# A change to a kernel

A Trainium2 kernel in raw Bass. Each change is traced through the code before it is run; then its result is given, and at the end why.

## The inputs

From the reference program:

~~~python
D_MODEL = 1024
BATCH = 1
SEQ = 256
DEPTH = 1
D_MIX = D_MODEL
D_MLSTM = D_MIX // 2
D_DIFF = D_MIX - D_MLSTM
ML_HEADS = 4
ML_HD = D_MLSTM // ML_HEADS
CONV_W = 4
CHUNK = 128
DA_HEADS = 4
DA_VD = D_DIFF // DA_HEADS
DA_QD = DA_VD // 2
Q_BLOCK = 128
REL_BUCKETS = 32
REL_MAX_DIST = 128
N_GROUPS = 4
EXP_PER_GROUP = 8
N_EXPERTS = N_GROUPS * EXP_PER_GROUP
TOP_K_FINE = 2
D_FF_EXP = 512
EPS = 1e-6
SUBLN_EPS = 1e-5
IN_COLS = 3 * D_MLSTM + 3 * D_DIFF
DEPTH_2 = 2
SSD_D_INNER = D_MODEL
SSD_HEADDIM = 64
SSD_HEADS = SSD_D_INNER // SSD_HEADDIM
SSD_GROUPS = 2
SSD_HPG = SSD_HEADS // SSD_GROUPS
SSD_STATE = 128
SSD_CONV = 4
SSD_CHUNK = 128
SSD_CONV_DIM = SSD_D_INNER + 2 * SSD_GROUPS * SSD_STATE
RET_HEADS = 4
RET_QK_DIM = 128
RET_HEAD_V = D_MODEL // RET_HEADS
RET_CHUNK = 128
ROPE_BASE = 10000.0
ATT_Q_HEADS = 16
ATT_KV_HEADS = 2
ATT_GROUP = ATT_Q_HEADS // ATT_KV_HEADS
ATT_HEAD_DIM = D_MODEL // ATT_Q_HEADS
WINDOW = 128
ATT_BLOCK = 128
N_BRANCH = 3
D_FF = 2816
def setup_inputs(seed=0):
    out = dict(first_inputs(seed))
    for name, value in second_inputs(seed + 1).items():
        if name != "x":
            out[name + "_2"] = value
    return out
def setup_inputs(seed=0):
    import zlib
    import numpy as np
    out = dict(_drawn_inputs(seed))
    spreads = {}
    factors = {'b_rg': 2.87, 'attn_sinks_2': 6.082}
    for name, (base, spread) in spreads.items():
        noise = np.random.default_rng([zlib.crc32(name.encode()), seed]).standard_normal(out[name].shape)
        drawn = base * np.exp(spread * noise) if base else spread * noise
        out[name] = __import__('jax').numpy.asarray(drawn.astype(out[name].dtype))
    for name, factor in factors.items():
        out[name] = (out[name] * factor).astype(out[name].dtype)
    return out
~~~

## The kernel

This version passes the check below. Parts that the changes do not touch are left out, as marked.

~~~python
from contextlib import ExitStack, contextmanager
import math
import concourse.bass as bass
import numpy as np
from concourse import mybir
P = 128
T = 256
TT = T // P
D = 1024
KT = D // P
UNIT = 2048
SLOTS = 6
# ... lines 13 to 15 left out
EXPERTS = 32
# ... lines 17 to 19 left out
CAP = 32
PASSES = T // CAP
QUAD = 4
QUADS = EXPERTS // QUAD
LAM_INIT = 0.8 - 0.6 * math.exp(-0.3 * 0)
EPS = 1e-6
# ... lines 26 to 34 left out
ATT_D = 64
# ... lines 36 to 57 left out
LAYER = [("gpre1", KT), ("gmix", KT), ("gpre2", KT), ("convw", CONV_T * 4), ("convb", CONV_T), ("wdt", KT * 16),
         ("gssd", KT), ("gret", KT), ("bgate", 3 * KT), ("dtbias", 1), ("alog", 1), ("dskip", KT), ("sinks", ATT_H)]
def offsets(table):
    out, at = {}, 0
# ... lines 62 to 71 left out
        assert name not in where, name
# ... lines 73 to 111 left out
WIDE = ([(1, 2), (1, 3)] + [(2, i) for i in range(4)], [(1, i) for i in range(4)] + [(2, i) for i in range(3)])
# ... lines 113 to 150 left out
MID_SPLIT = (("z.0", "zT", "xbc.3"), ("z.1", "ro", "rkT.1"), ("z.2", "columns", "dt"), ("z.3", "xdt", "xbc.4"),
# ... lines 152 to 200 left out
        (b, use), (of, held_use) = self.where[job], self.where[held]
# ... lines 202 to 219 left out
        return max(j for j, of in enumerate(self.slots) if of == s)
# ... lines 221 to 237 left out
class Flags:
    def __init__(self, make, prefix, per, l=None, before={}):
        self.make, self.prefix, self.per, self.l, self.before = make, prefix, per, l, before
        self.sems, self.raised, self.asked = {}, {}, {}
    def sem(self, name):
        if name not in self.sems:
            self.sems[name] = self.make(f"{self.prefix}{name}")
        return self.sems[name]
    def __getitem__(self, name):
        self.raised[name] = self.raised.get(name, 0) + 1
        return self.sem(name)
    def at(self, name, k=1):
        self.asked[name] = max(k, self.asked.get(name, 0))
        n = k + self.before.get(name, 0)
        assert n > 0, name
        return self.sem(name), (n if self.l is None else self.l * self.per.get(name, 1) + n)
# ... lines 254 to 258 left out
class Progress:
# ... lines 260 to 266 left out
    def sem(self, name):
        if name not in self.loads:
            self.loads[name] = self.make(name)
        return self.loads[name]
    def __getitem__(self, name):
        engine = self.where[name][0]
        self.raised[engine].append(name)
        return self.sems[engine]
    def at(self, name, k=1):
        engine, counts = self.where[name]
        return self.sems[engine], counts[k - 1]
    def settle(self):
        for engine, names in self.flat.items():
            assert self.raised[engine] == names, (engine, self.raised[engine])
class Chain:
    def __init__(self, engine, sem, base=0, per=0, l=None):
        self.engine, self.sem, self.base, self.per, self.l, self.n = engine, sem, base, per, l, 0
    def __call__(self, ins):
        self.n += 1
        n = self.base + self.n
        ins.then_inc(self.sem, 1)
        self.engine.wait_ge(self.sem, n if self.l is None else self.l * self.per + n)
# ... lines 289 to 292 left out
def split(ap, n):
    return ap.rearrange("p (n b) -> p n b", n=n)
class Memory:
    def __init__(self, area):
        self.area, self.at, self.high = area, 0, 0
    def take(self, n):
        ap = self.area[:, self.at:self.at + n]
        self.at += n
        self.high = max(self.high, self.at)
        return ap
def square_sums(act, x, scratch, sums, landed, flag):
    for t in range(TT):
        act.wait_ge(landed[t], 16)
        act.activation(scratch[:, t, :], x[:, t, :], ACT.Square, scale=D ** -0.5, accum_out=sums[:, t:t + 1]).then_inc(flag(), 1)
def root_of_mean(pool, step, out, eps, minus_half, flag):
    step(pool.tensor_tensor(out, out, eps, ALU.add))
    pool.tensor_tensor(out, out, minus_half, ALU.pow).then_inc(flag, 1)
def inverse_root(pool, step, out, sums, minus_half, width, eps, flag):
    step(pool.tensor_scalar(out, sums, 1.0 / width, eps, ALU.mult, ALU.add))
    pool.tensor_tensor(out, out, minus_half, ALU.pow).then_inc(flag, 1)
def turn_rows(pe, B, names, ps, src, ident, F, f):
    for t in range(TT):
        pe.wait_ge(*F.at(f"{f}.xn", t + 1))
# ... lines 316 to 364 left out
    at = BLOCKS[block].index(u) * UNIT
# ... lines 366 to 370 left out
        before = U.before(i)
# ... lines 372 to 377 left out
        if after_first is not None and i in after_first:
            after_first[i]()
def first_scalar(act, step, m, ps, B, U, F):
    square_sums(act, m.x, m.xn, m.ss, [F.sem(f"x_in{t}") for t in range(TT)], lambda: F["n1.ss"])
    act.wait_ge(F.sem("const_in"), 16)
# ... lines 383 to 429 left out
    act.activation(m.em, m.gcol[:, 8:16], ACT.Exp, scale=-1.0).then_inc(F["em"], 1)
# ... lines 431 to 435 left out
    for t in range(TT):
        for h in range(H1):
            for c in range(2):
# ... lines 439 to 441 left out
                act.activation(s, s, ACT.Exp, bias=m.dmax[:, n:n + 1],
                               accum_out=m.dsum[:, n:n + 1]).then_inc(F["ds_exp"], 1)
# ... lines 444 to 449 left out
    act.activation(m.hsq, m.hm, ACT.Square).then_inc(F["h_sq"], 1)
    def gate(i):
        job = f"z.{i}"
        act.wait_ge(*B.filled(job))
        act.activation(m.ez[:, 2 * i:2 * i + 2, :], split(ps[B.bank(job)][:], 2), ACT.Tanh, scale=0.5).then_inc(B.free(job), 1)
    def whole(c, scale):
        act.activation(m.yhi_first_r[:, c, :], m.yT[:, c, :], ACT.Copy, scale=scale).then_inc(F["y_hi"], 1)
# ... lines 457 to 460 left out
    act.activation(m.dsq, m.yd, ACT.Square).then_inc(F["d_sq"], 1)
# ... lines 462 to 477 left out
    act.activation(m.junk, m.x[:, 0, :], ACT.Square, scale=D ** -0.5, accum_out=m.ss[:, 0:1]).then_inc(F["n2.ss"], 1)
# ... lines 479 to 481 left out
    act.wait_ge(*F.at("n2.ss"))
    act.activation(m.junk, m.x[:, 1, :], ACT.Square, scale=D ** -0.5, accum_out=m.ss[:, 1:2]).then_inc(F["n2.ss"], 1)
    act.wait_ge(*F.at("lg_max"))
    for t in range(TT):
        act.activation(m.r.eg[:, t, :], m.r.lg[:, t, 0:4], ACT.Exp, bias=m.r.nmg[:, t:t + 1],
                       accum_out=m.r.sg[:, t:t + 1]).then_inc(F["lg_exp"], 1)
# ... lines 488 to 494 left out
        ins = copy(dst, bank, ACT.Copy) if odd else copy(dst, bank)
        ins.then_inc(F[flag] if flag else B.free(job), 1)
def first_pool(pool, step, m, B, F):
    step(pool.memset(m.half, -0.5))
    for t in range(TT):
        pool.wait_ge(*F.at("n1.ss", t + 1))
        inverse_root(pool, step, m.ss[:, t:t + 1], m.ss[:, t:t + 1], m.half[:, 0:1], 1, EPS, F["n1.rstd"])
    pool.wait_ge(F.sem("const_in"), 16)
# ... lines 503 to 506 left out
    for t in range(TT):
        pool.wait_ge(*F.at("n2.ss", t + 1))
        root_of_mean_of(pool, step, m, m.ss, t, F["n2.rstd"])
def first_vector(dve, step, m, ps, B, U, F, M):
# ... lines 511 to 514 left out
    for t in range(TT):
        dve.wait_ge(F.sem(f"x_in{t}"), 16)
        dve.wait_ge(*F.at("n1.rstd", t + 1))
        dve.tensor_scalar(m.xn[:, t, :], m.x[:, t, :], m.ss[:, t:t + 1], None, ALU.mult).then_inc(F["n1.xn"], 1)
# ... lines 519 to 523 left out
    dve.wait_ge(F.sem("const_in"), 16)
# ... lines 525 to 530 left out
    dve.wait_ge(F.sem("params"), 16)
# ... lines 532 to 584 left out
    scale = 64 ** -0.5
# ... lines 586 to 629 left out
        ins = dve.tensor_copy(m.den[:, heads], num[:, :, P])
# ... lines 631 to 687 left out
    def added(t):
# ... lines 689 to 697 left out
    def normal_rows(t):
        for n in range(2):
            dve.wait_ge(*B.drained(f"out.{n}.{t}"))
        dve.wait_ge(*F.at("n2.rstd", t + 1))
        dve.tensor_scalar(m.xn[:, t, :], m.x[:, t, :], m.ss[:, t:t + 1], None, ALU.mult).then_inc(F["n2.xn"], 1)
    normal_rows(0)
    dve.wait_ge(*F.at("n2.rstd", 2))
# ... lines 705 to 712 left out
        ins = dve.scalar_tensor_tensor(out=out, in0=padded[:, j:j + T], scalar=w[:, j:j + 1], in1=out,
                                       op0=ALU.mult, op1=ALU.add)
# ... lines 715 to 719 left out
        ins = dve.scalar_tensor_tensor(out=out, in0=padded[:, j:j + T], scalar=w[:, j:j + 1], in1=out,
                                       op0=ALU.mult, op1=ALU.add)
# ... lines 722 to 730 left out
    step(dve.tensor_reduce(stat, x, AX.X, ALU.add, negate=True))
    step(dve.tensor_scalar(stat, stat, 1.0 / width, None, ALU.mult))
    dve.tensor_tensor(x, x, bc(stat, list(x.shape)), ALU.add).then_inc(flag, 1)
def first_tensor(pe, m, ps, B, U, F):
    ident = m.c["ident"]
    ring = m.ring
    pe.wait_ge(F.sem("const_in"), 16)
# ... lines 738 to 768 left out
    pe.wait_ge(F.sem("params"), 16)
# ... lines 770 to 788 left out
        at = GATE_TILE * (k % 2)
# ... lines 790 to 796 left out
    for half, row in enumerate((m.frow[0], m.frow[5])):
# ... lines 798 to 809 left out
    for h in range(H1):
        for c in range(2):
            half = slice(c * 64, c * 64 + 64)
# ... lines 813 to 816 left out
    for hp in range(2):
        for c in range(2):
            B.claim(pe, f"ds1.{hp}.{c}")
        for k in range(2):
            for c in range(2):
                job, half, h = f"ds1.{hp}.{c}", slice(c * 64, c * 64 + 64), 2 * hp + k
# ... lines 823 to 898 left out
    for half in range(2):
        pe.wait_ge(*F.at("y_lo", half + 1))
# ... lines 901 to 951 left out
    for _ in range(n):
# ... lines 953 to 957 left out
    bank, chosen, before, ones = ps[B.bank("rank")], m.r.chosen, m.c["before"], m.c["ones"][:, 0:P]
# ... lines 959 to 970 left out
def route_vector(dve, step, m, ps, B, F, M, meanwhile):
# ... lines 972 to 974 left out
        ins = dve.scalar_tensor_tensor(out=r.lg[:, t, :], in0=ps[B.bank("route")][:, t * 36:(t + 1) * 36],
                                       scalar=m.ss[:, t:t + 1], in1=m.p["broute"], op0=ALU.mult, op1=ALU.add)
# ... lines 977 to 1003 left out
    step(dve.tensor_scalar(r.ranks[:, :, 0:EXPERTS], r.rank, m.c["first"][:, 0:1], None, ALU.subtract))
    moe_select(dve, m, m.sel, 0).then_inc(M["sel"], 1)
    for t in range(TT):
        ins = dve.tensor_tensor(r.ranks[:, t, EXPERTS:PASSES * EXPERTS].rearrange("p (q e) -> p q e", q=PASSES - 1),
                                r.rank[:, t, :].unsqueeze(1).to_broadcast([P, PASSES - 1, EXPERTS]),
                                bc(m.c["first"][:, 1:], [P, PASSES - 1, EXPERTS]), ALU.subtract)
    step(ins)
    dve.wait_ge(*B.drained("rank"))
    step(dve.tensor_tensor(r.over, bc(r.most, [P, PASSES]), m.c["first"], ALU.is_ge))
    step(dve.tensor_reduce(r.passes, r.over, AX.X, ALU.add))
    dve.tensor_scalar(r.turns_i, r.passes, float(QUADS), None, ALU.mult).then_inc(F["passes"], 1)
# ... lines 1015 to 1030 left out
        ins = dve.tensor_copy(r.gates[:, t, EXPERTS:].rearrange("p (q e) -> p q e", q=PASSES - 1),
                              r.gates[:, t, 0:EXPERTS].unsqueeze(1).to_broadcast([P, PASSES - 1, EXPERTS]))
# ... lines 1033 to 1041 left out
assert sorted(u for block in BLOCKS for u in block) == list(range(LOADS))
# ... lines 1043 to 1063 left out
    at = turn * QUAD
# ... lines 1065 to 1067 left out
        ins = dve.tensor_tensor(o[:, t], m.c["slot"].rearrange("p (e s) -> p e s", e=QUAD),
                                bc(cols[:, t, :], [P, QUAD, CAP]), ALU.is_equal)
# ... lines 1070 to 1073 left out
def added_since(n):
    return n + 3
# ... lines 1076 to 1078 left out
def moe_vector(dve, m, ps, M):
    r = m.r
    turns = dve.value_load(r.turns_i[0:1, 0:1], min_val=QUADS, max_val=QUADS * PASSES)
    with dve.Fori(0, turns) as i:
# ... lines 1083 to 1098 left out
        for q in range(4):
# ... lines 1100 to 1102 left out
            dve.tensor_tensor(xs, xs, ps[(SUM, TURN)[q % 2]][:], ALU.add).then_inc(M["added"], 1)
# ... lines 1104 to 1107 left out
def moe_scalar(act, m, ps, M):
    raise_ahead(act, M, "scalar")
    turns = act.value_load(m.r.turns_i[0:1, 0:1], min_val=QUADS, max_val=QUADS * PASSES)
# ... lines 1111 to 1131 left out
def moe_tensor(pe, m, ps, F, M, landed):
# ... lines 1133 to 1135 left out
    pe.wait_ge(*F.at("n2.xn", 2))
    moe_gather(pe, m, ps, M)
    pe.wait_ge(*F.at("passes"))
    turns = pe.value_load(m.r.turns_i[0:1, 0:1], min_val=QUADS, max_val=QUADS * PASSES)
# ... lines 1140 to 1144 left out
    with pe.Fori(0, turns) as i:
        pe.wait_ge(M["hidden"], since(i))
        for first, bank in ((0, GATE), (UP_UNIT, UP)):
# ... lines 1148 to 1156 left out
        pe.wait_ge(M["added"], added_since(i * 4))
# ... lines 1158 to 1169 left out
        def sums(n):
            pe.wait_ge(M["rows"], since(i * 2 + n + 1))
            for t in range(TT):
                if n == 1:
                    pe.wait_ge(M["added"], added_since(i * 4 + t + 1))
# ... lines 1175 to 1186 left out
def moe_loads(sp, m, B, U, F, M, landed, experts):
# ... lines 1188 to 1226 left out
    sp.wait_ge(*F.at("n2.ss", 2))
# ... lines 1228 to 1232 left out
    turns = sp.value_load(m.r.turns_i[0:1, 0:1], min_val=QUADS, max_val=QUADS * PASSES)
# ... lines 1234 to 1281 left out
def wide_end(pe, B, ps, jobs, parts, both, first):
    for c, job in enumerate(jobs):
# ... lines 1284 to 1286 left out
        if len(both[0].shape) == 4:
            halves = bank.rearrange("p (h t n) -> p h t n", h=2, t=TT)
        else:
            halves = split(bank, 2)
# ... lines 1291 to 1332 left out
def ffn_tensor(pe, m, ps, B, U, F, f):
# ... lines 1334 to 1348 left out
    def out_matmuls(parts, kk, n, t):
        job = f"{f}.out.{n}.{t}"
        turns = passes_of([x[:, kk, t * P:(t + 1) * P] for x in (m.hid_r, m.hidlo_r)],
# ... lines 1352 to 1377 left out
def ffn_scalar(act, step, m, ps, B, U, F, f, gain, next_unit, next_columns, written=None):
# ... lines 1379 to 1429 left out
def bridge_scalar(act, m, ps, B, F, f, next_columns, written=None):
    for n, t in OUT_ORDER:
        job = f"{f}.out.{n}.{t}"
        act.wait_ge(*B.filled(job))
        act.activation(m.xn[:, t, n * 512:(n + 1) * 512], ps[B.bank(job)][:], ACT.Square, scale=D ** -0.5,
                       accum_out=m.halves[:, n, t:t + 1]).then_inc(F[f"{f}.pss"], 1)
        if n == 1 and written is None:
# ... lines 1437 to 1439 left out
            act.activation(m.xn[:, t, :], m.x[:, t, :], ACT.Square, scale=D ** -0.5,
                           accum_out=m.ss[:, t:t + 1]).then_inc(F[f"{f}.ss"], 1)
def ffn_vector(dve, step, m, ps, B, U, F, f, gain, post, next_unit, next_columns, post_landed=None, written=None):
# ... lines 1443 to 1474 left out
def ffn_columns_vector(dve, m, ps, B, F, f, gain, t):
    for i in (0, 2):
        job, c = f"{f}.n.{i}", slice(2 * i, 2 * i + 2)
        dve.wait_ge(*turned(B, F, f, i, t))
        dve.tensor_tensor(m.hfull[:, c, t * P:(t + 1) * P], half_of(ps, B, job, t), bc(gain[:, c], [P, 2, P]),
                          ALU.mult).then_inc(F["whole"] if t == 0 else B.free(job), 1)
def ffn_parts_vector(dve, m, F, f):
    for t in range(TT):
        tokens = slice(t * P, (t + 1) * P)
# ... lines 1484 to 1487 left out
def bridge_vector(dve, m, ps, B, F, f, post, weight, next_columns, written=None):
    def scaled(t):
        dve.wait_ge(*F.at(f"{f}.rstd", t + 1))
        dve.tensor_scalar(m.xn[:, t, :], m.x[:, t, :], m.ss[:, t:t + 1], None, ALU.mult).then_inc(F[f"{f}.xn"], 1)
    for n, t in OUT_ORDER:
        job = f"{f}.out.{n}.{t}"
        c = slice(n * 512, (n + 1) * 512)
# ... lines 1495 to 1499 left out
        dve.scalar_tensor_tensor(out=m.xn[:, t, c], in0=ps[B.bank(job)][:], scalar=weight, in1=post[:, c],
                                 op0=ALU.mult, op1=ALU.mult).then_inc(B.free(job), 1)
        if n == 1:
            for half in range(2):
                dve.wait_ge(*B.drained(f"{f}.out.{half}.{t}"))
            dve.wait_ge(*F.at(f"{f}.prstd", t + 1))
            for of, lo, hi in PIECES if written is not None else ((t, 0, D),):
                if of == t:
                    dve.scalar_tensor_tensor(out=m.x[:, t, lo:hi], in0=m.xn[:, t, lo:hi], scalar=m.pr[:, t:t + 1],
# ... lines 1509 to 1512 left out
def root_of_mean_of(pool, step, m, out, t, flag):
    step(pool.tensor_tensor(out[:, t:t + 1], out[:, t:t + 1], m.c["eps"][:, 0:1], ALU.add))
    pool.tensor_tensor(out[:, t:t + 1], out[:, t:t + 1], m.half[:, 0:1], ALU.pow).then_inc(flag, 1)
def bridge_pool(pool, step, m, F, f, last=False):
    for t in range(TT):
        pool.wait_ge(*squared(F, f, 0, t))
        step(pool.tensor_tensor(m.pr[:, t:t + 1], m.halves[:, 0, t:t + 1], m.c["eps"][:, 0:1], ALU.add))
        pool.wait_ge(*squared(F, f, 1, t))
        step(pool.tensor_tensor(m.pr[:, t:t + 1], m.pr[:, t:t + 1], m.halves[:, 1, t:t + 1], ALU.add))
        pool.tensor_tensor(m.pr[:, t:t + 1], m.pr[:, t:t + 1], m.half[:, 0:1], ALU.pow).then_inc(F[f"{f}.prstd"], 1)
        if not last:
            pool.wait_ge(*F.at(f"{f}.ss", t + 1))
            root_of_mean_of(pool, step, m, m.ss, t, F[f"{f}.rstd"])
def layer_pool(pool, m, B, F, step, load_gain, load_next, last):
    bridge_pool(pool, step, m, F, "f1")
    pool.wait_ge(*F.at("o_var"))
    root_of_mean(pool, step, m.ov, m.c["eps"], m.half[:, 0:8], F["o_rstd"])
# ... lines 1530 to 1532 left out
    for i in range(4):
        pool.wait_ge(*B.drained(f"f2.n.{i}"))
    load_next()
    bridge_pool(pool, step, m, F, "f2", last)
CONV_PARTS = ((0, 8), (8, CONV_T))
def mix_tensor(pe, m, ps, B, U, F):
# ... lines 1539 to 1645 left out
    for half, row in enumerate((m.drow[0], m.drow[1])):
        for t in range(TT):
            o = (half * 2 + t) * 16
# ... lines 1649 to 1732 left out
    def scores(t, groups):
        per, keys = (4, P) if t == 0 else (2, T)
        for g in groups:
            for kv in range(2):
                B.claim(pe, f"as.{t}.{kv}.{g}")
            for k in range(per):
                for kv in range(2):
                    job, half = f"as.{t}.{kv}.{g}", slice(kv * 64, kv * 64 + 64)
                    mm = pe.matmul(ps[B.bank(job)][:, k * keys:(k + 1) * keys],
                                   m.aq[half, per * g + k, t * P:(t + 1) * P], m.akv[half, 0:keys], start=True, stop=True)
# ... lines 1743 to 1811 left out
def mid_unit_scalar(act, m, B, U, F, j):
    name, _, read = MID_SPLIT[j]
# ... lines 1814 to 1816 left out
def mix_columns_scalar(act, m, ps, B, F, t):
    for i in range(4):
        act.wait_ge(*turned(B, F, "mx", i, t))
        bank = half_of(ps, B, f"mx.n.{i}", t)
        for k in range(2):
            kk = 2 * i + k
            ins = act.activation(m.mh_r[:, t, kk, :], bank[:, k, :], ACT.Copy, scale=m.lp["gmix"][:, kk:kk + 1])
        ins.then_inc(F["mx.hi"], 1)
def mix_scalar(act, step, m, ps, B, U, F, next_unit, next_columns):
# ... lines 1826 to 1850 left out
    for i in range(6):
# ... lines 1852 to 1860 left out
        for n in (2 * i, 2 * i + 1):
            ins = act.activation(m.xc[:, n, :], m.xpad[:, n, 0:T], ACT.Identity, bias=lp["convb"][:, n:n + 1],
                                 scale=lp["convw"][:, 4 * n:4 * n + 1])
# ... lines 1864 to 1877 left out
    step(act.activation(m.drow[2][0:16, :], m.drow[2][0:16, :], ACT.Exp, scale=-1.0))
# ... lines 1879 to 1890 left out
    for t in range(TT):
        for i in range(2):
            job = f"ro.{t}.{i}"
            act.wait_ge(*B.filled(job))
            for k in range(2):
                n = t * RET_H + 2 * i + k
                ins = act.activation(m.roh[:, n, :], ps[B.bank(job)][:, k * T:(k + 1) * T], ACT.Copy,
                                     accum_out=m.ov[:, n:n + 1])
# ... lines 1899 to 1902 left out
    act.activation(m.omean, m.ov, ACT.Copy, scale=-1.0 / T).then_inc(F["o_mean"], 1)
    step(act.activation(m.oshift, m.ov, ACT.Copy, scale=-T ** -1.5))
    for n in range(TT * RET_H):
        ins = act.activation(m.osqh[:, n, :], m.roh[:, n, :], ACT.Square, scale=T ** -0.5, bias=m.oshift[:, n:n + 1],
                             accum_out=m.ov[:, n:n + 1])
# ... lines 1908 to 1916 left out
    def queries(i):
        job = f"aq.{i}"
        act.wait_ge(*B.filled(job))
        act.activation(m.aq[:, 2 * i:2 * i + 2, :], split(ps[B.bank(job)][:], 2), ACT.Copy,
                       scale=ATT_D ** -0.5).then_inc(B.free(job), 1)
# ... lines 1922 to 1929 left out
    for n in range(TT * RET_H):
        ins = act.activation(m.rgh[:, n, :], m.rgh[:, n, :], ACT.Copy, scale=m.ov[:, n:n + 1])
# ... lines 1932 to 1943 left out
    def gate(b, i):
        job = f"g.{b}.{i}"
        if is_wide("g", b, i):
            for k in range(2):
# ... lines 1948 to 1950 left out
                ins = act.activation(z, z, ACT.Tanh, bias=m.hbg[:, n:n + 1], scale=0.5)
# ... lines 1952 to 1958 left out
        for k in range(2):
            n = b * KT + 2 * i + k
            ins = act.activation(gates_of(m, i)[:, k, :], ps[B.bank(job)][:, k * T:(k + 1) * T], ACT.Tanh,
                                 bias=m.hbg[:, n:n + 1], scale=0.5)
# ... lines 1963 to 1965 left out
    for i in range(4):
        job = f"rT.{i}"
        act.wait_ge(*B.filled(job))
        for k in range(2):
            n = 2 * i + k
            ins = act.activation(m.yret[:, n, :], ps[B.bank(job)][:, k * T:(k + 1) * T], ACT.Copy,
                                 scale=lp["gret"][:, n:n + 1])
# ... lines 1973 to 1976 left out
    act.activation(m.ysum, m.zT, ACT.Square).then_inc(F["ssd_squares"], 1)
    for k in range(KT):
        ins = act.activation(m.yhi_r[1][:, k, :], m.zT[:, k, :], ACT.Copy, scale=lp["gssd"][:, k:k + 1])
# ... lines 1980 to 1983 left out
    def exponentials(t):
        act.wait_ge(*F.at("a_max", t + 1))
        for h in range(ATT_H):
            s = m.al[t][:, h, :]
            act.activation(s, s, ACT.Exp, bias=m.amax[:, t * 16 + h:t * 16 + h + 1],
                           accum_out=m.asum[:, t * 16 + h:t * 16 + h + 1]).then_inc(F["a_exp"], 1)
        act.wait_ge(*F.at("a_sink", t + 1))
        c = slice(t * 16, t * 16 + 16)
# ... lines 1992 to 2002 left out
    act.activation(m.srs, m.srs, ACT.Exp, scale=-0.5).then_inc(F["ssd_rs"], 1)
# ... lines 2004 to 2009 left out
    def halves(name, b, i):
# ... lines 2011 to 2038 left out
    halves("g", 1, 2)
    end_unit(6)
    halves("g", 1, 3)
# ... lines 2042 to 2044 left out
    for i in range(4):
        halves("b", 1, i)
        end_unit(8 + i)
    for i in range(4):
        halves("g", 2, i)
# ... lines 2050 to 2054 left out
    for i in range(3):
        halves("b", 2, i)
# ... lines 2057 to 2061 left out
    at = 2 * ((i + 2) % 4)
# ... lines 2063 to 2088 left out
def mix_vector(dve, step, m, ps, B, U, F, next_unit, next_columns):
# ... lines 2090 to 2143 left out
    for at in (32, 64, 96):
# ... lines 2145 to 2210 left out
        ins = dve.scalar_tensor_tensor(out=m.roh[:, n, :], in0=m.roh[:, n, :], scalar=m.omean[:, n:n + 1],
                                       in1=m.rgh[:, n, :], op0=ALU.add, op1=ALU.mult)
# ... lines 2213 to 2244 left out
    def maxima(t):
        c = slice(t * 16, t * 16 + 16)
# ... lines 2247 to 2262 left out
    def probabilities(t):
        c = slice(t * 16, t * 16 + 16)
# ... lines 2265 to 2267 left out
        step(dve.reciprocal(m.asum[:, c], m.asum[:, c]))
# ... lines 2269 to 2272 left out
    def halves_sum(name, b, i, out):
        first = 2 * WIDE["gb".index(name)].index((b, i))
        for c, job in enumerate(end_jobs(name, b, i)):
            dve.wait_ge(*F.at(f"{name}_half", first + c + 1))
# ... lines 2277 to 2317 left out
    dve.tensor_scalar(m.srs, ps[B.bank("ssum")][:, 0:T], 1.0 / D, EPS, ALU.mult, ALU.add).then_inc(B.free("ssum"), 1)
# ... lines 2319 to 2337 left out
    for b in (1, 2):
# ... lines 2339 to 2346 left out
        for i in range(4):
            end_unit(u + (4 if b == 1 else 5) + i)
            branch(b, i)
            if b == 2:
                c = slice(2 * i, 2 * i + 2)
# ... lines 2352 to 2360 left out
LAYER_PER = {f"{f}.{n}": k for f in ("f1", "mx", "f2")
             for n, k in (("ss", 2), ("rstd", 2), ("xn", 2), ("pss", 4), ("prstd", 2), ("x", 2))}
# ... lines 2363 to 2369 left out
LAYER_BEFORE = {f"f2.{n}": 2 for n in ("pss", "prstd", "x", "ss", "rstd", "xn")}
DVE_STEPS, ACT_STEPS, POOL_STEPS = 128, 3, 19
def lay_out(sb, both):
    m = type("Views", (), {})()
    m.x = sb("x", [P, TT, D], F32)[:]
    m.half = sb("minus_half", [P, 8], F32)[:]
    m.ss = sb("sums", [P, TT], F32)[:]
    m.pr = sb("post_roots", [P, TT], F32)[:]
    m.halves = split(sb("half_sums", [P, 2 * TT], F32)[:], 2)
    at, n = offsets(CONST)
# ... lines 2380 to 2382 left out
    layer, n_layer = offsets(LAYER)
    kept = n_second
    total, n_tail = 33064, 4704
    m.turns = sb("turns", [P, 1], I32)[:]
    with both(F32) as sb_f32:
        hT, ring = sb_f32("columns", KT * T), sb_f32("ring", SLOTS * UNIT)
        m.xn = split(sb_f32("rows", TT * D), TT)
        area = sb_f32("work", total)
        tail = sb_f32("tail", n_tail)
    with both(F32R) as sb_f32r:
# ... lines 2393 to 2395 left out
        extra_at = total - kept - UNIT
# ... lines 2397 to 2406 left out
    m.hT, m.hrows, m.hT_r = split(hT, KT), split(hT, TT), split(hT_r, KT)
    m.ring, m.ring_r = ([v[:, s * UNIT:(s + 1) * UNIT] for s in range(SLOTS)] for v in (ring, ring_r))
    S = Memory(area)
    S.at = total - kept
    m.second_area = S.take(n_second)
    m.s = {k: m.second_area[:, o:o + w] for k, (o, w) in second.items()}
    S = Memory(tail)
    S.at = n_tail - n_layer - 3 * D
    m.post, m.post2 = S.take(2 * D), S.take(D)
# ... lines 2416 to 2421 stand in the diff
    m.p = {k: m.first_area[:, o:o + w] for k, (o, w) in first.items()}
    m.gcols = m.p["g2"]
    r = m.r = type("Routing", (), {})()
    def t2(n):
        return split(W.take(TT * n), TT)
    gates_at = first["wmq"][0]
    r.gates = split(area[:, gates_at:gates_at + TT * PASSES * EXPERTS], TT)
    assert TT * PASSES * EXPERTS == first["wmq"][1]
    m.normf = area[:, gates_at - D:gates_at]
    assert gates_at - D >= first["g2"][1]
    r.ranks = t2(PASSES * EXPERTS + QUAD)
    r.turns_i = m.turns
    m_low_at = W.at
    m.sel, m.selg, m.selgT = t2(QUAD * CAP), t2(QUAD * CAP), W.take(T)
    m.hc = split(W.take(KT * P), KT)
    m.eg, m.hid, m.hidT, m.ym = W.take(FE), W.take(FE), W.take(4 * P), W.take(D)
    C = Memory(m.ym)
    def c2(n):
        return split(C.take(TT * n), TT)
    r.lg, r.eg, r.group, r.le, r.hot1, r.hot2 = c2(36), c2(4), c2(4), c2(8), c2(8), c2(8)
    r.by_group = C.take(TT * 32).rearrange("p (t g j) -> p t g j", t=TT, g=GROUPS)
    r.chosen, r.rank = c2(32), c2(32)
    r.best, r.best1, r.best2, r.nmg, r.sg, r.e2, r.w1, r.w2 = [C.take(2) for _ in range(8)]
    r.most, r.passes, r.over = C.take(1), C.take(1), C.take(PASSES)
    assert C.at <= D
    low_at = m_low_at
    m.ylo_first_r = split(area_r[:, low_at:low_at + KT * T], KT)
    at, n = first["bias"][0] + first["bias"][1] - UNIT, UNIT
    assert at >= first["wmq"][0] and low_at + 2 * UNIT <= W.at
    m.high = {"L": area_r[:, low_at:low_at + UNIT], "M": area_r[:, low_at + UNIT:low_at + 2 * UNIT],
              "P": area_r[:, at:at + n], "R": rows_r}
    m.xlo_first_r = split(rows_r, KT)
    m.yhi_first_r = m.hT_r
    dp1_at = W.at + 3 * UNIT
    m.high["D"] = area_r[:, dp1_at:dp1_at + UNIT]
    area_slots = [W.take(UNIT) for _ in range(SLOTS, 2 * SLOTS)]
    late_slots = [area[:, W.at + i * UNIT:W.at + (i + 1) * UNIT] for i in range(6)]
    tail_slots = [tail[:, i * UNIT:(i + 1) * UNIT] for i in range(2)]
    m.expert_slots = m.ring + area_slots + late_slots + tail_slots + [hT, area[:, at:at + UNIT]]
# ... lines 2461 to 2467 stand in the diff
    rest = Memory(area_slots[0])
    m.cpad = split(rest.take(4 * (T + 3)), 4)
    m.lamj = rest.take(128)
    rows_low = [rest.take(T) for _ in range(3)]
    assert rest.at <= UNIT
    halves = [[split(slot[:, i * 1024:(i + 1) * 1024], 4) for i in range(2)] for slot in area_slots]
    (mq, mk), (qd, kd) = halves[1], halves[2]
    m.dp = [v.rearrange("p (c h k) -> p c h k", c=2, h=H1) for v in (area_slots[4][:, 0:1024], area_slots[3])]
    v = halves[5][0]
    m.cols = {"mq": mq, "mk": mk, "qd": qd, "kd": kd, "v": v}
    m.cv, m.ez = [split(W.take(4 * T), 4) for _ in range(2)]
    m.frow = rows_low + [W.take(T) for _ in range(3)]
    me = W.take(H1 * 3 * P)
    m.me = split(me, H1)
    m.gcol, m.em = W.take(16), W.take(8)
    m.daT = split(W.take(3 * 4 * P), 3)
    m.xT = split(area[:, W.at:W.at + KT * T], KT)
    hm, hsq, yd = [W.take(8 * P) for _ in range(3)]
# ... lines 2486 to 2489 left out
    yT = W.take(KT * T)
# ... lines 2491 to 2493 left out
    m.dmax, m.dsum, m.den, m.hv, m.dv, m.lam = [W.take(n) for n in (16, 16, 8, 8, 8, 5)]
    assert W.at <= in_first - D, W.at
    W = Memory(area)
    R = Memory(area_r)
    shared_r = [R.take(UNIT) for _ in range(HI_BUFFERS)]
    m.hid_r, m.hidlo_r, m.both_r = split(R.take(FT * T), FT), split(R.take(FT * T), FT), split(R.take(KT * 2 * T), KT)
    m.whi_r = [shared_r[0], shared_r[1], hT_r, shared_r[2]]
    W.at = R.at
    m.fe = [W.take(T) for _ in range(2)]
    m.hfull = split(W.take(KT * T), KT)
    assert W.at <= extra_at
    W = Memory(area)
    R = Memory(area_r)
    R.at = HI_BUFFERS * UNIT
    m.mhi_r = [shared_r[2], extra_r, shared_r[0], shared_r[1]]
    R.take(KT * T)
# ... lines 2510 to 2512 left out
    rt, zT, xdt, _ = [W.take(KT * T) for _ in range(4)]
    al = W.take(ATT_H * 2 * P)
# ... lines 2515 to 2522 left out
    rv = W.take(TT * D)
    m.rv, m.aq, m.osqh = split(rv, TT), split(rv, KT), split(rv, 8)
    m.wdt_r = [area_r[:, W.at + 1024 + i * P:W.at + 1024 + (i + 1) * P] for i in range(2)]
    rw = W.take(RET_H * 3 * P)
    m.rw, m.akv = split(rw, RET_H), rw[:, 0:512]
    conv = W.take(CONV_T * (T + 3) + CONV_T * T)
# ... lines 2529 to 2534 left out
    assert turned_at % T == 0
# ... lines 2536 to 2541 left out
    m.mid_r = [homes[home] for _, home, _ in MID_SPLIT]
# ... lines 2543 to 2545 left out
    turned = W.take(KT * T)
# ... lines 2547 to 2551 left out
    m.dcol, m.acol, m.hbg = W.take(64), W.take(1), W.take(24)
    m.ov, m.omean, m.oshift = [W.take(8) for _ in range(3)]
    m.amax, m.asum, m.asink = W.take(32), W.take(32), W.take(32)
    assert W.at <= extra_at, (W.at, extra_at)
    return m
def build(nc, x, const, first, second, layer, post, post2, normf, w_first, w_experts, w_layers, out):
    with ExitStack() as ctx:
        def sb(name, shape, dt):
            return ctx.enter_context(nc.sbuf_tensor(name, shape, dt))
        def sem(name):
            return ctx.enter_context(nc.semaphore(name))
# ... lines 2563 to 2565 left out
                yield lambda name, n: own.enter_context(nc.sbuf_tensor(name, [P, n], dt))[:]
        m = lay_out(sb, both)
        ps = [ctx.enter_context(nc.psum_tensor(f"bank{b}", [P, 512], F32)) for b in range(BANKS)]
        full = [sem(f"bank{b}_full") for b in range(BANKS)]
        free = [sem(f"bank{b}_read") for b in range(BANKS)]
        landed = [sem(f"slot{s}_landed") for s in range(SLOTS)]
        parts = sem("unit_parts_read")
        F = Progress(sem, FIRST_ORDER)
        B1 = Banks(full, free, FIRST_JOBS, [0] * BANKS)
# ... lines 2575 to 2581 stand in the diff
        steps = {n: sem(f"{n}_step") for n in ("pool", "act", "dve")}
        layer_loads, table_loads, post_loads, post2_loads = [sem(n) for n in ("layer_loads", "table_loads", "post_loads",
                                                                              "post2_loads")]
        experts_landed = [sem(f"expert_slot{u}_landed") for u in range(EXPERT_SLOTS)]
        def layer_parts(l):
            B = Banks(full, free, LAYER_JOBS, B1.after(), l)
            U = Units(landed, parts, LAYER_UNITS, LAYER_SLOTS, *U1.after(), B, l)
            G = Flags(lambda n: flags[n] if n in flags else flags.setdefault(n, sem(n)), "b_", LAYER_PER, l, LAYER_BEFORE)
            return B, U, G
        raised = [{} for _ in range(LAYERS)]
# ... lines 2592 to 2596 left out
        def _(sp):
            for t in range(TT):
                sp.dma_start(m.x[:, t, :], x[0, t * P:(t + 1) * P, :]).then_inc(F.sem(f"x_in{t}"), 16)
            sp.dma_start(m.const[:], const).then_inc(F.sem("const_in"), 16)
# ... lines 2601 to 2603 left out
            load_units(sp, U1, m.ring, lambda i: w_first[i],
                       after_first={2: lambda: sp.dma_start(m.first_area, first).then_inc(F.sem("params"), 16),
                                    SLOTS - 1: fill_free})
            turns = moe_loads(sp, m, B1, U1, F, M, experts_landed, w_experts)
            sp.wait_ge(M["used"], turns * LOADS + 2)
            sp.sem_inc(F.sem("const_in"), 1)
            def last_experts(i):
                if i == min(SECOND_IN.values()):
                    sp.wait_ge(M["used"], turns * LOADS + max(SECOND_IN) + 1)
            for l in range(LAYERS):
                B, U, G = layer_parts(l)
                load_units(sp, U, m.ring, lambda i: w_layers[l, i], G.at("f2.pss", 0), None, last_experts if l == 0 else None)
                close(G)
            for i, (t, lo, hi) in enumerate(PIECES):
                sp.wait_ge(*written.at("out", i + 1))
                sp.dma_start(out[0, t * P:(t + 1) * P, lo:hi], m.x[:, t, lo:hi]).then_inc(F.sem("out_written"), 16)
            sp.wait_ge(F.sem("out_written"), len(PIECES) * 16)
        @block.gpsimd
        def _(pool):
            first = Chain(pool, steps["pool"])
            first_pool(pool, first, m, B1, F)
# ... lines 2625 to 2639 stand in the diff
            for l in range(LAYERS):
                B, U, G = layer_parts(l)
                def load_gain():
                    pool.dma_start(m.post2, post2[l].to_broadcast([P, D])).then_inc(post2_loads, 16)
                def load_next():
                    pool.dma_start(m.layer_area, layer[l + 1]).then_inc(layer_loads, 16)
                    pool.dma_start(m.post, post[l + 1].to_broadcast([P, 2 * D])).then_inc(post_loads, 16)
                step = Chain(pool, steps["pool"], first.n, POOL_STEPS, l)
                layer_pool(pool, m, B, G, step, load_gain, load_next, l == LAYERS - 1)
                assert step.n == POOL_STEPS - (TT if l == LAYERS - 1 else 0), step.n
                close(G)
            pool.wait_ge(layer_loads, (LAYERS + 1) * 16)
            pool.wait_ge(post_loads, (LAYERS + 1) * 16)
        @block.scalar
        def _(act):
            first = Chain(act, steps["act"])
            first_scalar(act, first, m, ps, B1, U1, F)
# ... lines 2657 to 2669 stand in the diff
                act.wait_ge(layer_loads, l * 16 + 16)
                ffn_columns_scalar(act, m, ps, B, G, "f1", m.lp["gpre1"], 0)
            def first_unit(l):
                B, U, G = layers[l]
                unit_hi(act, m, U, G, ffn_split_names("f1"), 0, m.whi_r)
            first_columns(0)
            first_unit(0)
            for l in range(LAYERS):
                B, U, G = layers[l]
                step = Chain(act, steps["act"], first.n, ACT_STEPS, l)
                ffn_scalar(act, step, m, ps, B, U, G, "f1", m.lp["gpre1"], lambda j: mix_unit_scalar(act, m, U, G, j),
                           lambda t: mix_columns_scalar(act, m, ps, B, G, t))
                mix_scalar(act, step, m, ps, B, U, G,
                           lambda j: unit_hi(act, m, U, G, ffn_split_names("f2"), j, m.whi_r),
                           lambda t: ffn_columns_scalar(act, m, ps, B, G, "f2", m.lp["gpre2"], t))
                more = l + 1 < LAYERS
                ffn_scalar(act, step, m, ps, B, U, G, "f2", m.lp["gpre2"], (lambda j: first_unit(l + 1)) if more else None,
                           (lambda t: first_columns(l + 1)) if more else None, None if more else written)
                assert step.n == ACT_STEPS, step.n
            for _, _, G in layers:
                close(G)
        @block.vector
        def _(dve):
            first = Chain(dve, steps["dve"])
            first_vector(dve, first, m, ps, B1, U1, F, M)
# ... lines 2695 to 2703 stand in the diff
                dve.wait_ge(layer_loads, l * 16 + 16)
                ffn_columns_vector(dve, m, ps, B, G, "f1", m.lp["gpre1"], 0)
            def first_unit(l):
# ... lines 2707 to 2721 stand in the diff
                step = Chain(dve, steps["dve"], first.n, DVE_STEPS, l)
                ffn_vector(dve, step, m, ps, B, U, G, "f1", m.lp["gpre1"], m.post[:, D:2 * D],
                           lambda j: mix_unit_vector(dve, m, U, G, j),
                           lambda t: mix_columns_vector(dve, step, m, ps, B, G, t), (post_loads, l * 16 + 16))
                dve.wait_ge(table_loads, 32)
                mix_vector(dve, step, m, ps, B, U, G,
                           lambda j: unit_lo(dve, m, U, G, "f2", ffn_split_names("f2"), j, m.whi_r),
                           lambda t: ffn_columns_vector(dve, m, ps, B, G, "f2", m.lp["gpre2"], t))
                more = l + 1 < LAYERS
                ffn_vector(dve, step, m, ps, B, U, G, "f2", m.lp["gpre2"], m.post2,
# ... lines 2732 to 2734 left out
                assert step.n == DVE_STEPS, step.n
            for _, _, G in layers:
                close(G)
        @block.tensor
        def _(pe):
# ... lines 2740 to 2743 left out
            for l in range(LAYERS):
# ... lines 2745 to 2748 left out
                ffn_tensor(pe, m, ps, B, U, G, "f2")
                close(G)
        F.settle()
        assert first_layer.raised == LAYER_BEFORE, first_layer.raised
        for l, of_layer in enumerate(raised):
            for n, k in of_layer.items():
                assert k == LAYER_PER.get(n, 1), (n, k)
            left_out = [n for n in LAYER_PER if n not in of_layer]
            assert left_out == ([f"f2.{n}" for n in ("ss", "rstd", "xn", "x")] if l == LAYERS - 1 else []), left_out
# ... lines 2758 to 2766 left out
def on_few(v, at=0):
# ... lines 2768 to 2770 left out
def pack(table, parts):
    for name, n in table:
        assert parts[name].shape == (P, n), (name, parts[name].shape)
    return np.concatenate([parts[name] for name, _ in table], axis=1)
# ... lines 2775 to 2785 left out
def kernel(**inputs):
# ... lines 2787 to 2792 left out
    arrays["const"] = pack(CONST, {
# ... lines 2794 to 2796 left out
        "first": rows(1 + CAP * np.arange(PASSES, dtype=np.float32)),
        "eps": np.full((P, 8), EPS, np.float32),
# ... lines 2799 to 2804 left out
    arrays["first"] = pack(FIRST, {
# ... lines 2806 to 2857 left out
    arrays["normf"] = a["normf_g"].reshape(1, D)
# ... lines 2859 to 2861 left out
    up = [a[n][0].reshape(QUADS, QUAD, KT, P, FE).transpose(0, 2, 3, 1, 4).reshape(QUADS, KT, P, UNIT)
          for n in ("w_eg", "w_eu")]
    down = a["w_ed"][0].reshape(QUADS, QUAD, 4, P, 2, 512).transpose(0, 4, 2, 3, 1, 5).reshape(QUADS, KT, P, UNIT)
# ... lines 2865 to 2867 left out
    order = ("x", "const", "first", "second", "layer", "post", "post2", "normf", "w_first", "w_experts", "w_layers")
# ... lines 2869 to 2876 left out
~~~

## The check

Each version is built for the chip and then run in the instruction-level simulator with its race detector on. The run must end, and the outputs must be finite and agree with the reference within bounds. A version can fail by a data race, a semaphore race, a deadlock, NaN or inf, wrong values, a read of memory that it has not written, or a refusal by the build. The simulator fills memory that was never written with NaN and refuses most reads of bytes that still belong to an earlier tile.

## Change 1, to the kernel above

~~~diff
--- before.py
+++ after.py
@@ -2416,6 +2416,10 @@
     early_scores = tail[:, S.at - 2 * D:S.at]
     m.layer_area = S.take(n_layer)
     m.lp = {k: m.layer_area[:, o:o + w] for k, (o, w) in layer.items()}
+    S = Memory(tail)
+    S.at = 2 * UNIT
+    m.gained_halves, m.norms, m.means = split(S.take(2 * TT), 2), split(S.take(2 * TT), TT), S.take(TT)
+    assert S.at <= n_tail - n_layer
     W = Memory(area)
     first, n_first = offsets(FIRST)
     m.first_area = W.take(n_first)
@@ -2461,7 +2465,8 @@
     slots_at = W.at - SLOTS * UNIT
     m.expert_pairs = [ring[:, i * 2 * UNIT:(i + 1) * 2 * UNIT] for i in range(SLOTS // 2)] \
         + [area[:, slots_at + i * 2 * UNIT:slots_at + (i + 1) * 2 * UNIT] for i in range(6)] + [tail[:, 0:2 * UNIT]]
-    m.spare = [area_slots[2][:, i * D:(i + 1) * D] for i in range(TT)]
+    m.gained = [area_slots[2][:, i * D:(i + 1) * D] for i in range(TT)]
+    m.spare = area_slots[3][:, 0:D // 2]
     assert W.at + 6 * UNIT <= total and 2 * UNIT <= n_tail - n_layer
     in_first = W.at + 6 * UNIT
     m.junk = area[:, in_first - D:in_first]
@@ -2575,7 +2580,7 @@
         U1 = Units(landed, parts, FIRST_UNITS, FIRST_SLOTS, [0] * SLOTS, LAYER_PARTS, B1)
         M = {n: sem(f"moe_{n}") for n in ("sel", "selg", "gathered", "columns", "used", "gate_silu", "dve_step", "hidden",
                                           "turned", "selgT", "hid_turned", "hidT", "rows", "summed", "added")}
-        gained = sem("gained_rows")
+        gained_first, gained = sem("gained_first_half"), sem("gained_second_half")
         written = Flags(sem, "last_", {})
         flags = {}
         first_layer = Flags(lambda n: flags[n] if n in flags else flags.setdefault(n, sem(n)), "b_", {})
@@ -2625,15 +2630,16 @@
             pool.wait_ge(*F.at("passes"))
             pool.dma_start(m.normf, normf.to_broadcast([P, D])).then_inc(table_loads, 16)
             pool.dma_start(m.layer_area, layer[0]).then_inc(layer_loads, 16)
+            turns = pool.value_load(m.r.turns_i[0:1, 0:1], min_val=QUADS, max_val=QUADS * PASSES)
+            pool.wait_ge(table_loads, 16)
             for t in range(TT):
-                root, mean = m.ss[:, t:t + 1], m.pr[:, t:t + 1]
-                pool.wait_ge(*first_layer.at("f2.pss", t + 1))
-                root_of_mean_of(pool, first, m, m.ss, t, first_layer["f2.prstd"])
+                pool.wait_ge(M["added"], added_since((turns - 1) * 4 + t))
+                pool.tensor_tensor(m.gained[t][:, 0:D // 2], m.x[:, t, 0:D // 2], m.normf[:, 0:D // 2],
+                                   ALU.mult).then_inc(gained_first, 1)
+            for t in range(TT):
                 pool.wait_ge(*first_layer.at("f2.prstd", t + 1))
-                pool.wait_ge(*first_layer.at("f2.ss", t + 1))
-                for _ in range(2):
-                    first(pool.tensor_tensor(mean, mean, root, ALU.mult))
-                root_of_mean_of(pool, first, m, m.pr, t, first_layer["f2.rstd"])
+                pool.tensor_tensor(m.norms[:, t, :], m.norms[:, t, :], m.half[:, 0:2], ALU.pow).then_inc(
+                    first_layer["f2.rstd"], 1)
             pool.wait_ge(*first_layer.at("f2.x", 2))
             pool.dma_start(m.post, post[0].to_broadcast([P, 2 * D])).then_inc(post_loads, 16)
             pool.dma_start(m.second_area, second).then_inc(table_loads, 16)
@@ -2657,13 +2663,16 @@
             act.wait_ge(*F.at("passes"))
             turns = moe_scalar(act, m, ps, M)
             for t in range(TT):
-                act.wait_ge(M["added"], turns * 4 + 2 + t)
-                act.activation(m.spare[t], m.x[:, t, :], ACT.Square, scale=D ** -0.5,
-                               accum_out=m.ss[:, t:t + 1]).then_inc(first_layer["f2.pss"], 1)
-                act.wait_ge(*first_layer.at("f2.pss", t + 1))
-                act.wait_ge(gained, t + 1)
-                act.activation(m.spare[t], m.xn[:, t, :], ACT.Square, scale=D ** -0.5,
-                               accum_out=m.pr[:, t:t + 1]).then_inc(first_layer["f2.ss"], 1)
+                for n in range(2):
+                    c = slice(n * D // 2, (n + 1) * D // 2)
+                    act.wait_ge(M["added"], added_since((turns - 1) * 4 + 2 * n + t))
+                    ins = act.activation(m.spare, m.x[:, t, c], ACT.Square, scale=D ** -0.5, accum_out=m.halves[:, n, t:t + 1])
+                    if n == 1:
+                        ins.then_inc(first_layer["f2.pss"], 1)
+                    act.wait_ge((gained_first, gained)[n], t + 1)
+                    ins = act.activation(m.spare, m.gained[t][:, c], ACT.Square, scale=D ** -0.5,
+                                         accum_out=m.gained_halves[:, n, t:t + 1])
+                ins.then_inc(first_layer["f2.ss"], 1)
             layers = [layer_parts(l) for l in range(LAYERS)]
             def first_columns(l):
                 B, U, G = layers[l]
@@ -2695,9 +2704,20 @@
             dve.wait_ge(*F.at("passes"))
             turns = moe_vector(dve, m, ps, M)
             dve.wait_ge(table_loads, 16)
-            for t in range(TT):
-                dve.wait_ge(M["added"], turns * 4 + 2 + t)
-                dve.tensor_tensor(m.xn[:, t, :], m.x[:, t, :], m.normf, ALU.mult).then_inc(gained, 1)
+            def gain(t):
+                dve.wait_ge(M["added"], added_since((turns - 1) * 4 + 2 + t))
+                c = slice(D // 2, D)
+                dve.tensor_tensor(m.gained[t][:, c], m.x[:, t, c], m.normf[:, c], ALU.mult).then_inc(gained, 1)
+            def roots_in(t):
+                total, mean = m.norms[:, t, 0:1], m.means[:, t:t + 1]
+                dve.wait_ge(*first_layer.at("f2.pss", t + 1))
+                first(dve.scalar_tensor_tensor(out=total, in0=m.halves[:, 0, t:t + 1], scalar=EPS, in1=m.halves[:, 1, t:t + 1],
+                                               op0=ALU.add, op1=ALU.add))
+                first(dve.reciprocal(m.norms[:, t, 1:2], total))
+                dve.wait_ge(*first_layer.at("f2.ss", t + 1))
+                first(dve.tensor_tensor(mean, m.gained_halves[:, 0, t:t + 1], m.gained_halves[:, 1, t:t + 1], ALU.add))
+                dve.tensor_scalar(m.norms[:, t, 1:2], mean, m.norms[:, t, 1:2], EPS, ALU.mult, ALU.add).then_inc(
+                    first_layer["f2.prstd"], 1)
             layers = [layer_parts(l) for l in range(LAYERS)]
             def first_columns(l):
                 B, U, G = layers[l]
@@ -2707,15 +2727,17 @@
                 B, U, G = layers[l]
                 unit_lo(dve, m, U, G, "f1", ffn_split_names("f1"), 0, m.whi_r)
             for t in range(TT):
+                gain(t)
+                roots_in(t)
+                dve.wait_ge(gained_first, t + 1)
                 dve.wait_ge(gained, t + 1)
-                dve.wait_ge(*first_layer.at("f2.prstd", t + 1))
-                dve.tensor_scalar(m.x[:, t, :], m.xn[:, t, :], m.ss[:, t:t + 1], None, ALU.mult).then_inc(first_layer["f2.x"], 1)
-                dve.wait_ge(*first_layer.at("f2.x", t + 1))
                 dve.wait_ge(*first_layer.at("f2.rstd", t + 1))
-                dve.tensor_scalar(m.xn[:, t, :], m.x[:, t, :], m.pr[:, t:t + 1], None,
+                dve.tensor_scalar(m.xn[:, t, :], m.gained[t], m.norms[:, t, 0:1], m.norms[:, t, 1:2], ALU.mult,
                                   ALU.mult).then_inc(first_layer["f2.xn"], 1)
                 if t == 0:
                     first_columns(0)
+                dve.tensor_scalar(m.x[:, t, :], m.gained[t], m.norms[:, t, 0:1], None, ALU.mult).then_inc(
+                    first_layer["f2.x"], 1)
             first_unit(0)
             for l in range(LAYERS):
                 B, U, G = layers[l]
~~~

### Trace

1. The diff, hunk by hunk.
 - `lay_out`, tail: adds `m.gained_halves`, `m.norms`, `m.means` at tail column 2*UNIT = 4096, 10 columns (4 + 4 + 2).
 - `lay_out`, slots: `m.spare` (two rows in `area_slots[2]`) becomes `m.gained`; the new `m.spare` is 512 columns of `area_slots[3]`.
 - `build`: semaphore `gained` is split into `gained_first` and `gained`.
 - gpsimd: loads `turns`, waits `table_loads` 16, multiplies the first half of each row of `m.x` by `m.normf` into `m.gained`, raising `gained_first`; then a `pow` on two columns of `m.norms`, raising `f2.rstd`. The old root chains go.
 - scalar: squares by half row, into `m.halves` and `m.gained_halves`, raising `f2.pss` and `f2.ss`.
 - vector: `gain(t)` for second halves, `roots_in(t)` raising `f2.prstd`.
 - vector loop: `m.xn` and `m.x` come from `m.gained` and `m.norms`.

2. Tail space. With `CONV_T` = 12 (taken from the 1536 convolution columns over 128), `n_layer` = 24 + 48 + 12 + 128 + 8 + 8 + 24 + 1 + 1 + 8 + 16 = 278. `n_tail - n_layer` = 4704 - 278 = 4426. The new columns run 4096 to 4106, so `assert S.at <= n_tail - n_layer` holds. `tail_slots` end at 4096, so expert loads do not touch them.
 `m.post` and `m.post2` occupy 1354 to 4426, so the new columns lie inside `m.post2` (3402 to 4426). Can a gain load overwrite a live root? Pool issues `m.post2` only through `load_gain`, after `pool.wait_ge(*first_layer.at("f2.x", 2))`. The second `f2.x` is raised by the last vector instruction that reads `m.norms`. Closed.

3. Operand legality. Every new pool operand is SBUF, so the PSUM ban on that engine is not touched. The vector operations start at partition 0. `reciprocal` and `scalar_tensor_tensor` with immediate `EPS` have forms used elsewhere in the kernel. `m.half[:, 0:2]` is filled by `pool.memset(m.half, -0.5)` at the start. `m.norms` columns 0 and 1 are both written in `roots_in` before `f2.prstd`, which pool waits for. Nothing unwritten is read here.

4. Semaphore counts of the layer flags. `f2.pss`: one per t, 2. `f2.ss`: 2. `f2.prstd`: 2 from vector. `f2.rstd`: 2 from pool. `f2.x` and `f2.xn`: 2 each. These match `LAYER_BEFORE`, which demands 2 for all six. The `Chain` bases use `first.n`, so the removed pool steps shift nothing fixed.

5. Possible cycle. Vector `gain(0)` raises `gained` to 1, then `roots_in(0)` waits `f2.pss` 1. Scalar at t = 0 needs `gained_first` 1 from pool for its n = 0 square, then `gained` 1. Pool needs only `table_loads` 16, which it issued itself, and `added`. After that `f2.ss` 1 lets vector raise `f2.prstd` 1, and pool, having done both first halves, raises `f2.rstd` 1. At t = 1 the same order repeats with 2. No wait needs something behind it, provided `added` reaches its values.

6. Values of `added`. In the vector loop each turn runs `for q in range(4)` with `dve.tensor_tensor(xs, xs, ps[(SUM, TURN)[q % 2]][:], ALU.add).then_inc(M["added"], 1)`: four raises per turn. The lines that give `added` its starting value and define `xs` are left out, so the base has to be fixed from printed waits.
 - PE: before `sums`, `added_since(i * 4)` = 4i + 3; at n == 1, `added_since(i * 4 + t + 1)`. For i = 0, t = 0 this is 4: the bank read by q = 0 must be free before the n = 1 sum reuses it. One add done equals 4 if the base is 3.
 - Old code: `turns * 4 + 2 + t`, for t = 1 is 4·turns + 3. That is the total with base 3, and every add is then done. A smaller base would never reach it; a larger base would have let a whole-row read precede the last add.
 Both agree: `added_since(k)` means exactly k adds are complete.

7. Which add writes which half? PE computes `sums(n)` with t inside and `q % 2` chooses the bank, so q = 2n + t writes `x[:, t, n*512:(n+1)*512]`. The old waits fit: t = 0 needs q = 2, count 4·turns + 2; t = 1 needs q = 3, count 4·turns + 3.

8. New waits, with 8 turns (the minimum, `QUADS`). Base 3 gives after the last turn's q = 0, 1, 2, 3 the values 32, 33, 34, 35; before q = 0 the value is 31.
 - Pool, t = 0: `added_since((turns - 1) * 4 + t)` = 28 + 3 = 31. It then reads `m.x[:, 0, 0:D // 2]`, which q = 0 of turn 7 writes in place and announces only at 32.
 - Pool, t = 1: 32, needed 33.
 - Scalar n = 0: t = 0 gives 31, needed 32; t = 1 gives 32, needed 33.
 - Scalar n = 1: t = 0 gives 33, needed 34; t = 1 gives 34, needed 35. The replaced lines waited 34 and 35 for the same halves.
 - Vector `gain`: 33 and 34, needed 34 and 35.
 Each is one short. With more turns all numbers move by 4 per turn and the gap stays.

9. Does another wait order pool's read? Before it stand `F.at("passes")`, raised before the loop, and `table_loads` 16, pool's own load. Neither depends on turn 7. At 31, turn 6's q = 3 is done and turn 7's q = 0 may still be pending or running. Scalar's first square likewise has only its `added` wait after `moe_scalar`, and the tail of that function is left out; whatever it holds cannot help pool.
 Vector's own `gain(0)` follows q = 2 in program order, but its wait of 33 covers only q = 1; the Trainium skill's VectorE page says the pipeline drain does not make a same-engine read after write safe without a semaphore.

10. `m.gained` also lies in `area_slots[2]`, an expert slot, and pool now writes it during the last turn. Which unit is in it then, and whether PE has finished reading it, depends on lines left out. This is left open and is not needed.

11. The accumulators: scalar's n = 0 squares carry no raise, but the Trainium skill's PSUM page calls the ScalarE queue strict FIFO, and the following n = 1 square raises the flag. `gained[t]` first halves are covered for vector by `gained_first`, second halves by `gained`. No further fault is drawn from these.

12. Weighing. Layout, operand forms, flag totals and absence of a cycle hold. The `added` thresholds do not: pool reads `m.x[:, 0, 0:512]` at a count reached before the last turn's add to those bytes, with nothing else ordering the two. The missing order exists on every schedule and the race detector should meet it before any output comparison; stale values in the squares and gained rows would be only a later result. The forecast is a data race on `m.x` between vector's last adds and the new early reads.

Verdict before the run: it fails with a data race (chance of passing: 4 in 100).

### Result

The version failed with a data race.

~~~text
RaceCondition: Single-core race (core 0)
WRITE(work) without proper synchronization with prior op WRITE(work) that updates expert_slot8_landed to 144, but this WRITE only waited on expert_slot8_landed >= 128. The prior op is SDMA packets on HWDGE queue of SP (qSPDynamicHW) engines 0,1,2,3,4,5,6,7,8,9,10,11,12,13,14,15 (#139 on engine 0).
Prior Instruction I-191 :  SP DMACopy out=[dt.float32@work_set+12579:[[33064, 128], [1, 4096]], R64[SP_bcreg0_lo:SP_bcreg0_hi]] in=[dt.float32@in_w_experts_set:R[SP_tmp_189][[4096, 128], [1, 4096]], R64[SP_bcreg0_lo:SP_bcreg0_hi]] queue=qSPDynamicHW mode=Copy oob_is_err=True cce_op=AluOpType.bypass single_packet=False ant_dge_precooked=True  update:S[expert_slot8_landed]+=16
Current Instruction I-815 :  PL TensorTensor wait:S[moe_added]>=R[Pool_tmp_812] out=[dt.float32@work_set+12579:[[33064, 128], [1, 512]]] in=[dt.float32@x_set:[[2048, 128], [1, 512]], dt.float32@work_set+27:[[33064, 128], [1, 512]]] op=AluOpType.mult  update:S[gained_first_half]++1
~~~

## Trying a fix

Step 8 found the short count: pool's `added` wait for t = 0 ends before the last turn's q = 0. Hence I-815, writing `m.gained[0]` at work+12579, knows only `expert_slot8_landed` 128, not I-191's 144, the slot question of step 10. All three engines' waits need one more add.

~~~diff
--- before.py
+++ after.py
@@ -2634,5 +2634,5 @@
             pool.wait_ge(table_loads, 16)
             for t in range(TT):
-                pool.wait_ge(M["added"], added_since((turns - 1) * 4 + t))
+                pool.wait_ge(M["added"], added_since((turns - 1) * 4 + t + 1))
                 pool.tensor_tensor(m.gained[t][:, 0:D // 2], m.x[:, t, 0:D // 2], m.normf[:, 0:D // 2],
                                    ALU.mult).then_inc(gained_first, 1)
@@ -2666,5 +2666,5 @@
                 for n in range(2):
                     c = slice(n * D // 2, (n + 1) * D // 2)
-                    act.wait_ge(M["added"], added_since((turns - 1) * 4 + 2 * n + t))
+                    act.wait_ge(M["added"], added_since((turns - 1) * 4 + 2 * n + t + 1))
                     ins = act.activation(m.spare, m.x[:, t, c], ACT.Square, scale=D ** -0.5, accum_out=m.halves[:, n, t:t + 1])
                     if n == 1:
@@ -2706,5 +2706,5 @@
             dve.wait_ge(table_loads, 16)
             def gain(t):
-                dve.wait_ge(M["added"], added_since((turns - 1) * 4 + 2 + t))
+                dve.wait_ge(M["added"], added_since((turns - 1) * 4 + 2 + t + 1))
                 c = slice(D // 2, D)
                 dve.tensor_tensor(m.gained[t][:, c], m.x[:, t, c], m.normf[:, c], ALU.mult).then_inc(gained, 1)
~~~

Each wait now covers the add of its own half; the largest is the total, `turns * 4 + 3`, so none hangs. The last turn's first sum likely follows PE's use of slot 8, but that order rests on left-out lines. A second risk is `m.spare`: the scalar squares now overwrite it without the `f2.pss` wait the old code had between them, and the detector may refuse that. The outcome is close to even. Chance of passing: 57 in 100.

The patched version failed with a data race.

~~~text
RaceCondition: Single-core race (core 0)
WRITE(work) without proper synchronization with prior op WRITE(work) which is Activation instruction #128, but this WRITE is only synchronized with Activation instructions through #126.
Prior Instruction I-1214 : ACT Activation wait:S[moe_added]>=R[Activation_tmp_1211] out=[dt.float32@work_set+14627:[[33064, 128], [1, 512]], dt.float32@half_sums_set:[[4, 128], [1, 1]]] in=[dt.float32@x_set:[[2048, 128], [1, 512]], 0, 0.03125, 0] func=ActivationFunctionType.Square 
Current Instruction I-1216 : ACT Activation wait:S[gained_first_half]>=1 out=[dt.float32@work_set+14627:[[33064, 128], [1, 512]], dt.float32@tail_set+4096:[[4704, 128], [1, 1]]] in=[dt.float32@work_set+12579:[[33064, 128], [1, 512]], 0, 0.03125, 0] func=ActivationFunctionType.Square 
~~~

### A second try, on top of the first

The first fault is gone: no `expert_slot8_landed` conflict is reported, and a fault it hid now shows. Prior I-1214 (#128) is the scalar square of `m.x` with n = 0; current I-1216 squares the gained half. Both write all 512 columns of `m.spare`, work+14627, and I-1216 waits only `gained_first_half` 1, which says nothing of I-1214. The change reduced two spare rows to one and dropped the `f2.pss` wait between squares. The same slip stands before the n = 1 square of `m.x`, between the two n = 1 squares, and from t = 0 to t = 1. A repair must complete each write before the next. `first` supplies this for the n = 0 squares; `f2.pss` and `f2.ss` already mark the others. Eight separate rows would need 4096 columns, twice one slot.

~~~diff
--- before.py
+++ after.py
@@ -2670,8 +2670,14 @@
                     if n == 1:
                         ins.then_inc(first_layer["f2.pss"], 1)
+                        act.wait_ge(*first_layer.at("f2.pss", t + 1))
+                    else:
+                        first(ins)
                     act.wait_ge((gained_first, gained)[n], t + 1)
                     ins = act.activation(m.spare, m.gained[t][:, c], ACT.Square, scale=D ** -0.5,
                                          accum_out=m.gained_halves[:, n, t:t + 1])
+                    if n == 0:
+                        first(ins)
                 ins.then_inc(first_layer["f2.ss"], 1)
+                act.wait_ge(*first_layer.at("f2.ss", t + 1))
             layers = [layer_parts(l) for l in range(LAYERS)]
             def first_columns(l):
~~~

All eight writes of `m.spare` now stand in a waited order, and each n = 0 sum is complete before the flag vector reads it by. `first` adds four steps, and the layer chains take their base from `first.n` afterwards, so the three steps per layer still count right. Flag raises stay at 2, and scalar waits only for its own finished squares, so no cycle arises. A further hidden overlap in left-out lines is the remaining risk. Chance of passing: 77 in 100.

The patched version passed the check.

The run confirms both repairs together in the simulator; the patched version was not run on a chip. The patch cures the fault and keeps the early half-row work. No printed line reads the squares left in `m.spare`, so on the printed lines the waits between its writes answer the race detector rather than a wrong value; they also complete each n = 0 sum before the flag that vector waits for. "A repair must complete each write before the next" is too strong: separate columns would also do. That the last turn's first sum follows PE's use of slot 8 was the first try's guess at left-out lines.

## Why change 1 failed

By the trace's base of 3, a reader must wait for the add that finishes its half. By that base, pool's write of `m.gained[0]` waited for 31, a count that orders it after only 128 of the 144 on `expert_slot8_landed`; by the Trainium skill's DMA page a load has landed only once its full increment of 16 has arrived. With one more add the conflict is no longer reported; the lines that tie the adds to that load are left out. Before the change, scalar reached that slot only after three of the last turn's adds, and its scratch rows were separate or waited for.

The first fault could show on a chip (not run): weights or products overwritten, or stale rows of `m.x`. The second rule is the detector's: two ScalarE writes of one scratch need a wait, an explicit drain or separate columns, even where nothing reads the scratch.

The trace in hindsight. The forecast of a data race was right, and step 8 decided it with one add too few.

Step 12 expects the report at "a data race on `m.x`". The first message reports two writes of `work` instead.

Step 10 met the true place, pool's write into an expert slot, but asked only which unit is there and whether PE has read it, not whether SP's load is ordered before the write. The answer was not needed for the verdict, but it was for the place.

The early read of `m.x` follows from step 8 but appears in no message; the patched version does not have it.

Step 11 discussed the order of the scalar squares but missed their shared `m.spare`, so a second race showed once the thresholds were mended. The patched version puts a wait between its writes. Steps 6 and 7 rested partly on left-out lines.

To carry over. When a change moves work earlier into a weight-streaming loop, compute each new threshold against the last add it needs, and check that a wait also covers the last DMA into any slot reused as scratch. Then check that successive writes of one scratch are ordered by a wait or an explicit drain, or use separate columns, even when all are on ScalarE.
